# A change to a kernel

A Trainium2 kernel in raw Bass. Each change is traced through the code before it is run; then its result is given, and at the end why.

## The inputs

From the reference program:

~~~python
D_MODEL = 1024
BATCH = 1
SEQ = 256
DEPTH = 2
GRID_W = 64
CTX_LEN = 256
D_FF = ((8 * D_MODEL // 3 + 255) // 256) * 256
HALF_STEP = 0.5
N_MOD = 9
RMS_EPS = 1e-6
NEG_INF = -1e30
CONV_CH = D_MODEL // 4
CONV_K = 3
POOL_CH = D_MODEL // 4
POOL_WINDOWS = (2, 4, 8, 16)
POOL_GROUP = POOL_CH // 4
NA_HEAD_DIM = 64
NA_CH = D_MODEL // 2
NA_HEADS = NA_CH // NA_HEAD_DIM
NA_KH_MAX = 8
NA_KW = 16
NA_QC = 16
NA_KB = NA_QC + NA_KW - 1
D_MIX = CONV_CH + POOL_CH + NA_CH
OFF_B = CONV_CH
OFF_C = 2 * CONV_CH
OFF_P = 3 * CONV_CH
OFF_Q = 3 * CONV_CH + POOL_CH
OFF_K = OFF_Q + NA_CH
OFF_V = OFF_K + NA_CH
D_IN = OFF_V + NA_CH
HEAD_DIM = 64
SWA_Q_HEADS = 8
SWA_KV_HEADS = 2
SWA_WINDOW = 128
SB_HEADS = 8
SB_Q_BLOCK = 128
MOBA_HEADS = 8
MOBA_BLOCK = 256
MOBA_TOPK = 3
MOBA_Q_CHUNK = 16
BRANCH_WIDTH = 512
N_BRANCHES = 3
D_FF_2 = 2816
CONV_WIDTH = 3
ROPE_THETA = 10000.0
D_IN_2 = sum(IN_SIZES)
_drawn_inputs = setup_inputs
def setup_inputs(seed=0):
    out = dict(first_inputs(seed))
    for name, value in second_inputs(seed + 1).items():
        if name != "x":
            out[name + "_2"] = value
    return out
def setup_inputs(seed=0):
    import zlib
    import numpy as np
    out = dict(_drawn_inputs(seed))
    spreads = {}
    factors = {'b_mod': 2.696,
     'norm_g': 3.592,
     'rpb': 8.0,
     'norm_mix_2': 3.762,
     'sinks_2': 7.261,
     'norm_ffn_2': 2.798,
     'conv_b_2': 5.707,
     'norm_final_2': 2.822}
    for name, (base, spread) in spreads.items():
        noise = np.random.default_rng([zlib.crc32(name.encode()), seed]).standard_normal(out[name].shape)
        drawn = base * np.exp(spread * noise) if base else spread * noise
        out[name] = __import__('jax').numpy.asarray(drawn.astype(out[name].dtype))
    for name, factor in factors.items():
        out[name] = (out[name] * factor).astype(out[name].dtype)
    return out
~~~

## The kernel

This version passes the check below. Parts that the changes do not touch are left out, as marked.

~~~python
import concourse.bass as bass
from concourse import mybir
from contextlib import ExitStack
import numpy as np
F32 = mybir.dt.float32
F32R = mybir.dt.float32r
ALU = mybir.AluOpType
ACT = mybir.ActivationFunctionType
AX = mybir.AxisListType
P = 128
D = 1024
KD = D // P
# ... lines 13 to 15 left out
FT = DFF // P
# ... lines 17 to 22 left out
N_QKV = 30
N_GATE = 24
SWA_TILES = 6
# ... lines 26 to 30 left out
SLOTS = 4
# ... lines 32 to 39 left out
def constant_table():
# ... lines 41 to 70 left out
    at, cols = 0, {}
    for name, a in parts.items():
        cols[name] = (at, at + a.shape[1])
        at += a.shape[1]
    return np.concatenate([a.astype(np.float32) for a in parts.values()], 1), cols
# ... lines 76 to 79 left out
        self.kind, self.n, self.k, self.width, self.source, self.start = kind, n, k, width, source, start
        self.more = more
# ... lines 82 to 84 left out
def build_program(nc, x, c, ctx, c_ctx, w_mod, b_mod, norm_g, ffn_w_in, ffn_w_out, w_in, conv_w, pool_w,
# ... lines 86 to 90 left out
    at = base
    for name, size in (("x", 16 * K), ("h", 32 * K), ("g", 40 * K), ("raw", 16 * K), ("hi", 16 * K), ("lo", 16 * K),
                       ("mod", 16 * K), ("bias", 12 * K), ("vt", 9 * K + 256), ("scr", 16 * K)):
        region[name] = at
        at += size
    top = [at]
# ... lines 97 to 107 left out
    U = fixed("U", [P, N_IN, 512], F32, region["g"])
# ... lines 109 to 115 left out
    bias_t = fixed("bias_t", [P, 8, 6, 64], F32, region["bias"])
# ... lines 117 to 132 left out
    spread_copy = fixed("spread_copy", [P, S], F32, region["bias"] + 10 * K)
# ... lines 134 to 138 left out
    raw = fixed("raw", [P, SLOTS, 1024], F32, region["raw"])
# ... lines 140 to 152 left out
    k_swap = fixed("k_swap", [P, S], F32, region["bias"] + 8 * K)
    rope_t = fixed("rope_t", [P, 2, S], F32, region["bias"] + 9 * K)
# ... lines 155 to 188 left out
    assert n_row_tiles <= 6, n_rows
    vecs = small("vecs", [P, n_row_tiles * P])
    assert top[0] <= nc.sbuf_usable_end, (top[0], nc.sbuf_usable_end)
# ... lines 192 to 203 left out
    def vec(name, index, n=1):
        i = vec_at[name] + index
# ... lines 206 to 231 left out
    acc_free = sem("acc_free")
    quad_in = [sem("quad_in0"), sem("quad_in1")]
    quad_first_in = [[sem(f"quad_first_in{q}_{half}") for half in range(2)] for q in range(3)]
# ... lines 235 to 318 left out
    def gemm(kind, n, k, width, source, **more):
        ph = Phase(kind, n, k, width, source, units[0], **more)
        ph.g0 = hidden[0]
        ph.gm0 = hidden[0] - GLU_TILES
        ph.h0 = splits[0] - KD
# ... lines 324 to 327 left out
        if kind in ("glu", "conv_glu"):
            hidden[0] += n // 2
        before = [p for what, p in plan if what == "gemm"][-1:]
        ph.pend = before[0].quad0 + before[0].n // 4 - 1 if before and before[0].quads else None
# ... lines 332 to 335 left out
        if plan and plan[-1][0] == "norm" and plan[-1][1]["kind"] in ("plain", "double"):
            ph.more["raw_first"] = nm = plan[-1][1]
            nm["next"] = ph
        if plan and plan[-1][0] == "norm" and plan[-1][1].get("halves"):
            ph.more["halved"] = nm = plan[-1][1]
            nm["next"] = ph
        moving = more.get("moving", "h")
        follows_norm = bool(plan) and plan[-1][0] == "norm"
        ph.after_store = kind == "store" and bool(plan) and plan[-1][0] == "gemm" and plan[-1][1].kind == "store"
        if moving == "merged" or kind == "store" and follows_norm:
# ... lines 346 to 348 left out
        elif moving == "g" or kind in ("glu", "conv_glu") and follows_norm:
# ... lines 350 to 361 left out
        nm = dict(kind=kind, r=n_norm[0], h0=splits[0], a0=affines[0], x0=raws[0], rs0=rs_count[0],
                  sq0=sets["sq"], add0=sets["add"], set0=sets["set"], root0=sets["root"], half0=sets["half"], **more)
# ... lines 364 to 410 left out
    def ffn(width, w1, w2, seg, stats, conv_layer=None, quads_at={}, then_read={}):
        for third, tiles in enumerate(THIRDS):
            gemm("glu" if conv_layer is None else "conv_glu", 2 * tiles, KD, width,
# ... lines 414 to 419 left out
    for layer in range(DEPTH):
# ... lines 421 to 434 left out
        if last:
            gemm("store", 4, KD, S, plain_source(w_in[layer], 1024), moving="h", dst="U", f0=8, scale_first=True)
            gemm("store", 4, KD, 512, plain_source(w_in[layer], 1536), moving="h", dst="U", f0=12)
        else:
            gemm("store", 8, KD, 512, plain_source(w_in[layer], 1024), moving="h", dst="U", f0=8, scale_first=True)
        width = S if last else 512
        tiles = (16, 17, 18, 19, 6, 7, 0, 1, 4, 5, 2, 3)
        fill = gemm("fill", 12, KD, width, tile_source(w_in[layer], tiles), moving="h", dst="U", tiles=tiles,
                    widths=(512,) * 4 + (width,) * 8)
        mixed = dict(layer=layer, streams=1 if last else 2, fill=fill)
        plan.append(("mixers", mixed))
        attend = dict(block=1, layer=layer, streams=1 if last else 2, fill=fill, mixed=mixed)
# ... lines 447 to 453 left out
    for layer in range(DEPTH):
        norm("double" if layer == 0 else "plain", gain=("norm_mix", layer * KD))
        gemm("store", SWA_TILES, KD, S, plain_source(w_in_2[layer]), moving="h", dst="U2", f0=0)
        fill = gemm("fill", N_QKV - SWA_TILES + N_GATE, KD, S, plain_source(w_in_2[layer], SWA_TILES * P), moving="h", dst="U2",
                    tiles=tuple(range(SWA_TILES, N_QKV + N_GATE)), widths=(S,) * (N_QKV - SWA_TILES + N_GATE), layer=layer)
        plan.append(("attend", dict(block=2, layer=layer, streams=1, fill=fill, h0=norms[-1]["h0"])))
# ... lines 460 to 469 left out
    assert quads[0] == DEPTH * LAYER_QUADS
    counts = dict(job=0, masked=0, swa=0, inv=0, pv=0, out=0, vt=0, misc=0, sb=0, rope=0, bias=0)
    all_jobs = []
    def value_step(j, region):
        counts["pv"] += 1
        j["pv"], j["region"], j["out_free"] = counts["pv"], region, counts["out"]
    def out_step(j):
        counts["out"] += 1
        j["out"] = counts["out"]
    def new_job(what, pair, qt, layer):
        swa = what == "swa"
        counts["masked"] += what != "ctx"
        counts["swa"] += swa
        counts["inv"] += 2 if swa else 1
        n = counts["job"]
        counts["job"] += 1
        return dict(n=n, what=what, pair=pair, qt=qt, layer=layer, c0=4 * (n % 4), masked=counts["masked"],
                    swa=counts["swa"], inv=counts["inv"], first=False)
    def add_job(at, j, start, weights, turn, values):
        at(start, "scores", j)
        at(start + weights, "weights", j)
        at(start + turn, "turn", j)
        at(start + values, "values", j)
        if j["what"] != "near" or j["qt"] == 1:
# ... lines 494 to 501 stand in the diff
        def at(tick, what, arg):
            ticks.setdefault(tick, []).append((what, arg))
        tick = 0
        last_of = {}
        for q in range(at_["fill"].n):
            parts = at_["fill"].more["widths"][q] // S
            for part in range(parts):
                at(tick, "unit", (q, part, parts))
                tick += 1
# ... lines 511 to 517 stand in the diff
        for pair in range(4):
            if two:
                jobs.append(new_job("ctx", pair, 0, layer))
            jobs += [new_job("near", pair, qt, layer) for qt in range(2)]
        for m, j in enumerate(jobs):
            if two:
# ... lines 524 to 531 stand in the diff
        steps = [("mix_step", k) for k in Y_ORDER]
        items = items[:last_turn] + [("conv_in", None), ("conv_out", None)] + steps[0:1] + [items[last_turn]] + steps[1:2] + \
            [("pooled", None)] + tail + items[last_value:] + steps[2:]
        at_["jobs"] = jobs
        return items
    def block2_items(at_):
        layer = at_["layer"]
        ticks = {}
        def at(tick, what, arg):
            ticks.setdefault(tick, []).append((what, arg))
        for q in range(at_["fill"].n):
            at(q, "unit", (q, 0, 1))
        for tick, tiles in ((0, (4,)), (1, (0, 1)), (2, (2, 3)), (17, (18, 19)), (20, (22, 23)), (24, (20, 21)), (26, (24, 25))):
            r = dict(tiles=tiles, r=counts["rope"])
            counts["rope"] += 1
            at(tick, "rope", r)
            at(tick + 1, "rope_add", r)
        at(1, "swap", None)
        for tick, j in ((4, 0), (12, 1), (14, 2), (25, 3), (28, 4)):
            at(tick, "turn_v", j)
        jobs = [new_job("swa", pair, 0, layer) for pair in range(4)]
        for m, j in enumerate(jobs):
            add_job(at, j, SWA_FIRST + 2 * m, 1, 3, 4)
        sb = []
        for pair in range(4):
            z = dict(pair=pair, n=counts["sb"], first=pair == 0)
            counts["sb"] += 1
            sb.append(z)
            at(12 + pair, "sb_scores", z)
            at(16 + pair // 2, "sb_log", z)
            at(19 + pair, "sb_remain", z)
            at(21 + pair, "sb_values", z)
            at(21 + pair, "sb_out", z)
        moba = [new_job("moba", pair, 0, layer) for pair in range(4)]
        for m, j in enumerate(moba):
            j["first"] = m == 0
            add_job(at, j, 25 + 4 * m, 2, 3, 4)
# ... lines 569 to 575 stand in the diff
        ph["bias0"] = counts["bias"]
        if ph["block"] == 1:
            counts["bias"] += 6
            ph["items"] = block1_items(ph)
        else:
            ph["items"] = block2_items(ph)
        done, seen = [], []
        ph["vt_at"], ph["misc_at"], ph["rope_at"] = {}, {}, {}
        ph["pv0"] = counts["pv"]
        for what, arg in ph["items"]:
            if what == "values":
                if arg["what"] == "near":
                    value_step(arg, 0)
                elif arg["what"] == "ctx":
                    value_step(arg, 1)
                else:
                    value_step(arg, arg["pair"] % 2)
                done.append(arg["n"])
            elif what == "sb_values":
                value_step(arg, arg["pair"] % 2)
            elif what in ("out", "sb_out"):
                out_step(arg)
            elif what == "scores":
# ... lines 599 to 603 left out
            elif what == "rope":
# ... lines 605 to 608 left out
        assert done == sorted(done) and seen == sorted(seen)
# ... lines 610 to 613 left out
        if ph["block"] == 2:
# ... lines 615 to 620 left out
        if ph["block"] == 1:
# ... lines 622 to 625 left out
    for kind, ph in plan:
        if kind == "gemm" and ph.kind == "branch":
            ph.more["outs"] = outs
        elif kind == "mixers":
# ... lines 630 to 637 left out
            ph["unit_of"] = {f: ph["fill"].start + q + 1 for q, f in enumerate(ph["fill"].more["tiles"])}
        elif kind == "attend":
            outs = ph["outs"]
    def vt_tiles(at_, j):
        if at_["block"] == 1:
            return (16 + j,)
        return ((5,), (14, 15), (16, 17), (26, 27), (28, 29))[j]
    def vt_col(at_, j):
        return 512 * j if at_["block"] == 1 else max(0, 512 * j - S)
    def stored(at_, tile):
        ph = at_["fill"]
        tiles = ph.more["tiles"]
        return ph.start + (tiles.index(tile) + 1 if tile in tiles else 0)
# ... lines 651 to 653 left out
        what, hp = j["what"], j["pair"]
# ... lines 655 to 705 left out
        if ph.kind in ("glu",) or (m == "h" and ph.more.get("dst") == "U"):
# ... lines 707 to 717 left out
    def _(sp):
# ... lines 719 to 730 left out
        def load(ph, i, u):
# ... lines 732 to 736 left out
            sp.dma_start(raw[:, slot, 0:kk * cc].rearrange("p (k c) -> p k c", c=cc), weights).then_inc(raw_in[slot], 16)
# ... lines 738 to 744 left out
        for kind, ph in plan:
# ... lines 746 to 761 left out
            if ph.kind in ("branch", "fill"):
# ... lines 763 to 775 left out
    def _(act):
        def split_ahead(ph, u, i):
            t = ph.start + u + AHEAD + ph.stride * i
            slot = (ph.start + u + AHEAD) % SLOTS
            if isinstance(t, int) and t >= total:
                return
            act.wait_ge(raw_in[slot], 16 * ((ph.start + u + AHEAD) // SLOTS + 1) + 16 // SLOTS * ph.stride * i)
            at_least(act, acc_done, t - 3)
            act.activation(w_hi[:, slot, :], raw[:, slot, :], ACT.Copy).then_inc(hi_done, 1)
# ... lines 785 to 798 left out
        def first_split(t):
            act.wait_ge(raw_in[t], 16)
            act.activation(w_hi[:, t, :], raw[:, t, :], ACT.Copy).then_inc(hi_done, 1)
# ... lines 802 to 820 left out
        def root_half(nm, s):
            act.wait_ge(stat_done, nm["set0"] + s + 1)
            act.activation(rstd_tok[:, 2 * s:2 * s + 2], STATS[s][:, 0:2], ACT.Sqrt, scale=1.0 / D, bias=eps[:, 0:1]) \
               .then_inc(rms_done, 1)
        def high_half(nm, s, k):
            seg = nm["seg"]
            act.wait_ge(n_mul, nm["a0"] + KD * s + k + 1)
            act.activation(H_hi[:, k, s * S:s * S + S], nm["tile"][:, k, :], ACT.Identity,
                           bias=modv[:, seg, 0, k, s:s + 1]).then_inc(h_hi_done, 1)
        def residual_halves(ph):
            nm = ph.more["halves"]
            split_ahead(ph, 0, 1)
# ... lines 833 to 837 left out
            split_ahead(ph, 1, 1)
            square_half(nm, 1, 4)
            split_ahead(ph, 2, 1)
# ... lines 841 to 843 left out
            split_ahead(ph, 3, 1)
# ... lines 845 to 850 left out
            split_ahead(nm["next"], 0, 0)
            for k in range(6, KD):
                high_half(nm, 0, k)
        def act_gemm(ph):
            k = ph.kind
            squares = k == "residual" and ph.more["stats"]
            def square_after(f):
                act.wait_ge(acc_free, ph.start + f + 1)
                src = X[:, f, 0:ph.width] if ph.more["seg"] is not None else X2[:, f, :]
                nm = ph.more.get("raw_split")
                if "ends" in ph.more:
                    square(ph.more["norm_next"], f, src)
                    act.activation(T2[:, f, :], src, ACT.Copy, scale=vec("norm_final", f)).then_inc(final_gain, 1)
                    return
                square(ph.more["norm_next"], f, src, vec("final_g", f) if nm and nm["kind"] == "double" else None)
                if nm:
                    if nm["kind"] == "double":
                        act.wait_ge(gain_done, 1)
                    act.activation(XG_hi[:, f, :], src, ACT.Copy, scale=gain_of(nm, f)).then_inc(xg_hi, 1)
            width = ph.width
            if squares:
                act.activation(warm[:, ph.more["norm_next"]:ph.more["norm_next"] + 1], eps[:, 0:1], ACT.Sqrt)
            def step(i, first, last, n_units=ph.stride):
# ... lines 874 to 881 stand in the diff
                        square_after(4 * i + u - 1)
                    v = u
                    b = (ph.start + v) % 4
                    if k == "glu":
                        step_end = ph.start + ph.stride * (i + 1)
                        if v < 2:
                            act.wait_ge(acc_done, t + 1)
                            at_least(act, acc_free, step_end - ph.stride - 2 + 2 * v)
                            act.activation(sil[:, v, 0:width], bank[b][:, 0:width], ACT.Silu).then_inc(silu_done, 1)
                        else:
                            act.wait_ge(acc_free, step_end + 2 * (v - 3))
                            act.activation(G_hi[:, 2 * i + v - 2, 0:width], g32[:, v - 2, 0:width],
                                           ACT.Copy).then_inc(g_hi_done, 1)
                    elif k == "conv_glu":
                        layer, third = ph.more["layer"], ph.more["third"]
                        if u < 2 and not first:
                            hidden_hi(ph, i - 1, u)
                        f = (0 if u < 2 else FT) + third * 8 + 2 * i + u % 2
                        g = ph.g0 + 2 * i + u % 2
                        if u == 1:
                            silu_conv(ph, i, 0)
                        if u == 2:
                            silu_conv(ph, i, 1)
                        if first and "raw_first" in ph.more:
                            act.wait_ge(rs_done, ph.more["raw_first"]["rs0"] + u + 1)
# ... lines 907 to 914 left out
                        act.activation(dst[:, u % 2, 0:S], bank[b][:, 0:S], ACT.Identity,
                                       scale=vec("conv_w_2", (layer * 3 + 2) * 2 * FT + f),
                                       bias=vec("conv_b_2", layer * 2 * FT + f)).then_inc(conv0_done, 1)
# ... lines 918 to 938 left out
            if k == "conv_glu":
# ... lines 940 to 947 left out
        def act_norm_stats(nm):
# ... lines 949 to 952 left out
            if nm["kind"] == "first":
                act.wait_ge(tok_sq, 3)
                act.wait_ge(stat_done, 1)
                act.activation(rstd_tok[:, 0:4], row_sum[:, 0:4], ACT.Sqrt, scale=1.0 / D, bias=eps[:, 0:1]).then_inc(rms_done, 1)
                return
            if "next" in nm:
                split_ahead(nm["next"], 0, 0)
# ... lines 960 to 962 left out
            ins = act.activation(rstd_tok[:, 0:width // P], stat_of(nm)[:, 0:width // P], ACT.Sqrt, scale=1.0 / D, bias=eps[:, 0:1])
            if nm["kind"] == "double":
                ins = act.activation(rstd_tok[:, 2:4], rstd_tok[:, 2:4], ACT.Sqrt, scale=1.0 / D, bias=eps2[:, 0:1])
            ins.then_inc(rms_done, 1)
        def act_norm(nm):
# ... lines 968 to 975 left out
            if nm.get("halves"):
                for k in range(KD):
                    high_half(nm, 1, k)
                    if k in (2, 5) and nm["next"].width == S:
                        split_ahead(nm["next"], 1 if k == 2 else 2, 0)
                return
            if nm["kind"] == "first":
                first_split(0)
                first_split(1)
                act.wait_ge(mod_ready, 1)
                for k in range(KD):
                    act.wait_ge(n_mul, nm["a0"] + k + 1)
                    for s in range(2):
                        ins = act.activation(H_hi[:, k, s * S:s * S + S], T1[:, k, s * S:s * S + S], ACT.Identity,
                                             bias=modv[:, 0, 0, k, s:s + 1])
                    ins.then_inc(h_hi_done, 1)
                    if k == 1:
                        first_split(2)
            elif nm["kind"] == "mod":
                seg = nm["seg"]
                for k in range(KD):
                    act.wait_ge(n_mul, nm["a0"] + k + 1)
                    act.activation(H_hi[:, k, 0:S], T1[:, k, 0:S], ACT.Identity, bias=modv[:, seg, 0, k, 0:1]) \
                       .then_inc(h_hi_done, 1)
            elif nm["kind"] in ("plain", "double"):
                for k in range(KD):
                    act.wait_ge(n_mul, nm["a0"] + k + 1)
# ... lines 1003 to 1008 stand in the diff
            for j in range(2):
                act.activation(U[:, 4 + j, 0:w], U[:, j, 0:w], ACT.Copy,
                               scale=vec("conv_w", (layer * 3 + 1) * 2 + j)).then_inc(mix_act, 1)
        def act_pooled(mx):
            layer = mx["layer"]
            for s in range(mx["streams"]):
                act.wait_ge(mix_pe, mx["pe0"] + 2 * s + 2)
                for j in range(2):
                    act.activation(U[:, 6 + j, s * S:s * S + S], bank[4 + s][:, j * S:j * S + S], ACT.Copy,
                                   scale=vec("pool_scale", layer * 2 + j)).then_inc(mix_act, 1)
        def act_unit(at_, q, part, parts, split=True):
            ph = at_["fill"]
            if part == 0 and split:
                split_ahead(ph, q % 4, q // 4)
            if part == parts - 1:
                f = ph.more["tiles"][q]
                width = ph.more["widths"][q]
                src = bank[q % 2][:, 0:width]
                act.wait_ge(acc_done, ph.start + q + 1)
                if at_["block"] == 1:
                    act.activation(U[:, f, 0:width], src, ACT.Copy).then_inc(acc_free, 1)
                elif f < N_QKV:
                    act.activation(U2[:, f, :], src, ACT.Copy).then_inc(acc_free, 1)
                else:
                    act.activation(gates[:, f - N_QKV, :], src, ACT.Identity,
                                   bias=vec("b_gate", at_["layer"] * N_GATE + f - N_QKV)).then_inc(acc_free, 1)
        def act_scores(j):
            n, c0, what = j["n"], j["c0"], j["what"]
            act.wait_ge(max_done, n + 1)
            at_least(act, pt_done, n - 1)
            if j["first"]:
                act.wait_ge(pv_done, j["free_z"])
            if what == "near":
                cols = [(0, 512, 0)]
            elif what == "ctx":
                cols = [(0, S, 0), (S, 512, 1)]
            else:
                cols = [(0, P, 0), (P, 384, 1)]
            for a, b, si in cols:
                for e in range(2):
                    c = c0 + (2 * e + si if what == "ctx" else 2 * si + e)
                    ins = act.activation(probs[:, n % 2, e, a:b], score2[:, e, a:b], ACT.Exp, bias=neg_max[:, c:c + 1],
                                         accum_out=row_sum[:, c:c + 1])
            if what == "swa":
                act.wait_ge(sink_ready, j["swa"])
                ins = act.activation(sink_e[:, c0:c0 + 4], sink_e[:, c0:c0 + 4], ACT.Exp)
# ... lines 1055 to 1067 left out
        def act_sb_log(z):
            j = z["pair"]
            act.wait_ge(sb_log, z["log0"] + 8 + j)
            act.activation(sb_e[j][:, :, :], sb_e[j][:, :, :], ACT.Ln, bias=ones[:, 0:1]).then_inc(sb_log, 1)
# ... lines 1072 to 1075 left out
        def act_sigmoid(at_, i):
            ph = at_["fill"]
            act.wait_ge(acc_free, ph.start + N_QKV - SWA_TILES + 8 * i + 8)
            act.activation(gates[:, 8 * i:8 * i + 8, :], gates[:, 8 * i:8 * i + 8, :], ACT.Sigmoid).then_inc(gate_done, 1)
        def act_attend(at_):
            split, turned = set(), set()
            for what, arg in at_["items"]:
                if what == "unit":
                    act_unit(at_, *arg, split=arg[0] not in split)
                elif what == "scores":
                    if arg["what"] == "swa":
                        q = SWA_FIRST + 2 * arg["pair"]
                        split_ahead(at_["fill"], q % 4, q // 4)
# ... lines 1089 to 1109 left out
        for kind, ph in plan:
            if kind == "tokens":
                act_tokens()
            elif kind == "gemm" and ph.kind != "fill":
# ... lines 1114 to 1121 left out
    def _(dve):
        def split_ahead(ph, u, i):
            t = ph.start + u + AHEAD + ph.stride * i
            slot = (ph.start + u + AHEAD) % SLOTS
            if isinstance(t, int) and t >= total:
                return
            dve.wait_ge(hi_done, t + 1)
            dve.tensor_tensor(w_lo[:, slot, :], raw[:, slot, :], w_hi[:, slot, :].bitcast(F32),
                              ALU.subtract).then_inc(lo_done, 1)
# ... lines 1131 to 1150 left out
        def quad_sums(q, to=None):
# ... lines 1152 to 1193 left out
        def first_split(t):
            dve.wait_ge(hi_done, t + 1)
            dve.tensor_tensor(w_lo[:, t, :], raw[:, t, :], w_hi[:, t, :].bitcast(F32), ALU.subtract).then_inc(lo_done, 1)
# ... lines 1197 to 1266 left out
        def spread_raw(ph, u):
            nm = ph.more["raw_first"]
# ... lines 1269 to 1310 left out
        def residual_halves(ph):
            nm = ph.more["halves"]
            split_ahead(ph, 0, 1)
# ... lines 1314 to 1317 left out
            split_ahead(ph, 1, 1)
# ... lines 1319 to 1321 left out
            split_ahead(ph, 2, 1)
# ... lines 1323 to 1330 left out
            split_ahead(ph, 3, 1)
# ... lines 1332 to 1342 left out
            dve.wait_ge(acc_done, t + 1)
            dve.tensor_tensor(U2[:, ph.more["f0"] + u, :], bank[t % 4][:, 0:S], spread_copy[:, :], ALU.mult).then_inc(acc_free, 1)
        def dve_gemm(ph):
            k, width = ph.kind, ph.width
            nm_first = ph.more.get("raw_first")
            if nm_first:
                dve.wait_ge(rs_copied, nm_first["x0"] // KD + 1)
            if k == "residual":
                dve.wait_ge(acc_free, ph.start)
                if m_of(ph) == "merged":
                    dve.wait_ge(final_mul, KD)
                if ph.more["seg"] is not None:
                    dve.wait_ge(mod_ready, 2 * ph.more["seg"] + 2)
            def step(i, first, last, n_units=ph.stride):
                raw = first and nm_first is not None
                if raw and k == "conv_glu":
                    spread_raw(ph, 2)
                for u in range(n_units):
                    t = ph.start + u + ph.stride * i
                    if u == 0 and quad_before(ph, i, first) is not None:
                        quad_reduce(quad_before(ph, i, first))
                    if quad_now(ph, i, first) is not None:
                        early = first and k == "residual"
# ... lines 1366 to 1372 stand in the diff
                    if k == "glu":
                        if v >= 2:
                            g = ph.g0 + 2 * i + v - 2
                            dve.wait_ge(acc_done, t + 1)
                            dve.wait_ge(silu_done, g + 1)
                            at_least(dve, g_lo_done, g - 1)
                            dve.tensor_tensor(g32[:, v - 2, 0:width], bank[b][:, 0:width], sil[:, v - 2, 0:width],
                                              ALU.mult).then_inc(acc_free, 2)
                    elif k == "conv_glu":
                        layer, third = ph.more["layer"], ph.more["third"]
                        f = (0 if u < 2 else FT) + third * 8 + 2 * i + u % 2
                        dst = (sil if u < 2 else g32)[:, u % 2, 0:S]
                        m = 2 * ph.gm0 + 4 * i + u
                        if raw and u == 3:
                            spread_raw(ph, u)
                        dve.wait_ge(conv0_done, m + 1)
                        dve.scalar_tensor_tensor(dst[:, 1:S], bank[b][:, 0:S - 1],
                                                 vec("conv_w_2", (layer * 3 + 1) * 2 * FT + f), dst[:, 1:S],
                                                 ALU.mult, ALU.add).then_inc(conv1_done, 1)
                        dve.wait_ge(conv1_done, m + 1)
                        dve.scalar_tensor_tensor(dst[:, 2:S], bank[b][:, 0:S - 2],
                                                 vec("conv_w_2", layer * 3 * 2 * FT + f), dst[:, 2:S],
                                                 ALU.mult, ALU.add).then_inc(acc_free, 1)
# ... lines 1396 to 1414 left out
                    elif k == "store" and first and ph.more.get("scale_first"):
                        if not (narrow and u < 2):
                            scaled_store(ph, u)
                    elif k == "store":
# ... lines 1419 to 1421 left out
                        if raw and u > 0:
                            scaled_raw(ph, u)
                        elif not raw and nm_first is not None:
                            scaled_raw(ph, 4 * i + u)
                        elif not raw:
# ... lines 1427 to 1455 left out
        def dve_norm_stats(nm):
            r, width = nm["r"], stat_width(nm)
            if nm.get("halves"):
                diag_half(nm, 1)
                split_ahead(nm["next"], 0, 0)
                return
            if "next" in nm:
                split_ahead(nm["next"], 0, 0)
# ... lines 1464 to 1476 left out
        def dve_norm(nm):
            width, kind = nm.get("width", S), nm["kind"]
            if nm.get("halves"):
                for k in range(KD + 2):
# ... lines 1481 to 1484 left out
                    if k in (4, 7) and nm["next"].width == S:
                        u = 0 if k == 4 else 1
                        scaled_store(nm["next"], u)
                        split_ahead(nm["next"], u + 1, 0)
# ... lines 1489 to 1496 left out
                    dve.tensor_scalar(tokens_out[:, 0, fh * 512:fh * 512 + 512], bank[4 + fh][:, :], rstd_tok[:, 0:1], None,
                                      ALU.mult).then_inc(final_copy, 1)
                return
            dve.wait_ge(rstd_spread, nm["set0"] + 1)
            if kind == "mod":
                dve.wait_ge(mod_ready, 2 * nm["seg"] + 1)
                seg = nm["seg"]
                for k in range(KD + 2):
                    if k < KD:
                        dve.scalar_tensor_tensor(T1[:, k, 0:S], X[:, k, 0:S], modv[:, seg, 1, k, 0:1], STAT[:, 0:S],
                                                 ALU.mult, ALU.mult).then_inc(n_mul, 1)
                    if k >= 2:
                        dve.wait_ge(h_hi_done, nm["h0"] + k - 1)
                        dve.scalar_tensor_tensor(H_lo[:, k - 2, 0:S], T1[:, k - 2, 0:S], modv[:, seg, 0, k - 2, 0:1],
                                                 H_hi[:, k - 2, 0:S].bitcast(F32), ALU.add, ALU.subtract).then_inc(h_lo_done, 1)
            else:
                dve.tensor_copy(spread_copy[:, :], spread_of(nm)).then_inc(rs_copied, 1)
                for k in range(KD):
                    if k == 4 and nm["next"].kind == "conv_glu":
                        dve.wait_ge(rs_copied, nm["x0"] // KD + 1)
                        spread_raw(nm["next"], 0)
                        spread_raw(nm["next"], 1)
                    if k == 6 and nm["next"].kind == "store":
# ... lines 1520 to 1527 stand in the diff
                                         ALU.mult, ALU.mult).then_inc(final_mul, 1)
        def dve_conv_in(mx):
            layer, streams = mx["layer"], mx["streams"]
            w, d0 = streams * S, mx["dve0"]
            dve.wait_ge(acc_free, mx["unit_of"][5])
            dve.tensor_tensor(U[:, 0:2, 0:w], U[:, 4:6, 0:w], U[:, 0:2, 0:w], ALU.mult).then_inc(mix_dve, 1)
            for j in range(2):
                z = U[:, j, 0:w].rearrange("p (s t) -> p s t", t=S)
                y = U[:, 4 + j, 0:w].rearrange("p (s t) -> p s t", t=S)
                dve.wait_ge(mix_act, mx["act0"] + j + 1)
                dve.scalar_tensor_tensor(y[:, :, 1:S], z[:, :, 0:S - 1], vec("conv_w", layer * 6 + j), y[:, :, 1:S],
                                         ALU.mult, ALU.add).then_inc(mix_dve, 1)
                dve.wait_ge(mix_dve, d0 + 2 * j + 2)
                dve.scalar_tensor_tensor(y[:, :, 0:S - 1], z[:, :, 1:S], vec("conv_w", layer * 6 + 4 + j), y[:, :, 0:S - 1],
                                         ALU.mult, ALU.add).then_inc(mix_dve, 1)
        def dve_conv_out(mx):
            w, d0 = mx["streams"] * S, mx["dve0"]
            y = U[:, 4:6, 0:w]
            dve.wait_ge(acc_free, mx["unit_of"][3])
            dve.wait_ge(mix_dve, d0 + 5)
            dve.tensor_tensor(y, y, U[:, 2:4, 0:w], ALU.mult).then_inc(mix_dve, 1)
            dve.wait_ge(mix_dve, d0 + 6)
            dve.tensor_copy(U_r[:, 0:2, 0:w], y).then_inc(mix_dve, 1)
# ... lines 1551 to 1568 left out
        def dve_turn_v(at_, j):
            w = P * (4 if at_["block"] == 1 else 2 * len(vt_tiles(at_, j)))
# ... lines 1571 to 1664 left out
            dve.scalar_tensor_tensor(sb_z[:, z["pair"], :, :], score2[:, :, 0:384], SCALE, mask, ALU.mult, ALU.add) \
# ... lines 1666 to 1677 left out
        def dve_attend(at_):
            for what, arg in at_["items"]:
                if what == "unit":
# ... lines 1681 to 1683 left out
                    if part == 0:
                        split_ahead(at_["fill"], q % 4, q // 4)
# ... lines 1686 to 1691 left out
                elif what == "bias":
# ... lines 1693 to 1696 left out
                elif what == "rope":
# ... lines 1698 to 1716 left out
        for kind, ph in plan:
# ... lines 1718 to 1722 left out
            elif kind == "gemm" and ph.kind != "fill":
                dve_gemm(ph)
                if "raw_first" in ph.more and ph.more["raw_first"]["kind"] == "double":
# ... lines 1726 to 1733 left out
    def _(pool):
# ... lines 1735 to 1776 left out
        def pool_gemm(ph):
            k, width = ph.kind, ph.width
            if k in ("glu", "conv_glu"):
# ... lines 1780 to 1800 left out
        def pool_mixers(mx):
# ... lines 1802 to 1809 left out
            for s in range(streams):
# ... lines 1811 to 1824 left out
                assert n[0] == mx["q_pool"][s]
# ... lines 1826 to 1840 left out
        for kind, ph in plan:
            if kind == "gemm" and ph.kind != "fill":
# ... lines 1843 to 1847 left out
            elif kind == "attend":
                if ph["block"] == 1:
# ... lines 1850 to 1854 left out
                else:
                    for what, arg in ph["items"]:
                        if what == "rope":
                            pool_rope(arg)
    @blk.tensor
    def _(pe):
# ... lines 1861 to 1940 left out
        def step_halved(ph):
            nm = ph.more["halved"]
# ... lines 1943 to 2024 left out
        def pe_gemm(ph):
# ... lines 2026 to 2029 left out
            def step(i, first, last, n_units=ph.stride):
                raw = ph.more.get("raw_first") if first or ph.kind == "store" else None
                if ph.kind == "branch":
                    xh, xl = O_hi, O_lo
                elif raw:
# ... lines 2035 to 2037 left out
                for u in range(n_units):
# ... lines 2039 to 2046 left out
                    if joint and u == 0 and raw:
                        raw_units(ph, joint, raw)
# ... lines 2049 to 2114 left out
            elif "raw_first" in ph.more and n4 > 2:
# ... lines 2116 to 2122 left out
            elif "halved" in ph.more:
# ... lines 2124 to 2135 left out
        def after_raw(ph, i):
            return "raw_first" in ph.more and ph.kind != "store" and isinstance(i, int) and i == 1
# ... lines 2138 to 2160 left out
        def pe_spread(nm):
# ... lines 2162 to 2167 left out
            elif nm["kind"] != "final":
                spread_read.append((acc_free, nm["next"].start + 4))
        def pe_norm_stats(nm):
            if "next" not in nm:
# ... lines 2172 to 2188 left out
                      .then_inc(mix_pe, 1)
        def pe_mix_step(at_, k):
            ph, mx = at_["after"], at_["mixed"]
            if k >= 4:
                pe.wait_ge(o_done, at_["pair_out"][k - 4])
            elif k >= 2:
                pe.wait_ge(mix_split, 2 * mx["layer"] + 2)
            else:
                pe.wait_ge(mix_dve, mx["mix_end"])
            first, last = k == Y_ORDER[0], k == Y_ORDER[-1]
            if first:
                pe.wait_ge(acc_free, ph.start)
            for v in range(Y_JOINT):
                b = (ph.start + v) % 4
                if first:
                    pe.wait_ge(lo_done, ph.start + v + 1)
                ins = y_product(ph, bank[b], b, k, first, last)
                if last:
                    ins.then_inc(acc_done, 1)
        def pe_unit(at_, q, part, parts):
            ph = at_["fill"]
            t = ph.start + q
            width = ph.more["widths"][q]
# ... lines 2212 to 2218 stand in the diff
                wh, wl = (w[:, t % SLOTS, k * P:k * P + P] for w in (w_hi, w_lo))
                o = bank[q % 2][:, 0:width]
                pe.matmul(o, wh, xh[:, k, 0:width], start=k == 0, stop=False)
                pe.matmul(o, wl, xh[:, k, 0:width], start=False, stop=False)
                ins = pe.matmul(o, wh, xl[:, k, 0:width], start=False, stop=k == KD - 1)
            if part == parts - 1:
                ins.then_inc(acc_done, 1)
        def pe_turn_v(at_, j):
            src = U if at_["block"] == 1 else U2
            tiles = vt_tiles(at_, j)
            pe.wait_ge(acc_free, stored(at_, tiles[-1]))
            at_least(pe, misc_read, at_["misc_at"]["v", j])
            col = 0
            for tile in tiles:
                for tb in range(4 if at_["block"] == 1 else 2):
                    ins = pe.transpose(MISC[:, col:col + P], src[:, tile, tb * P:tb * P + P], ident)
                    col += P
            ins.then_inc(vt_t, 1)
        def pe_rope(at_, r):
            w, t0 = len(r["tiles"]), r["tiles"][0]
            pe.wait_ge(acc_free, stored(at_, r["tiles"][-1]))
            at_least(pe, misc_read, at_["misc_at"]["r", r["r"]])
            pe.matmul(MISC[:, 0:w * S], rot, U2[:, t0:t0 + w, :], start=True, stop=True).then_inc(rope_pe, 1)
        def pe_scores(at_, j):
# ... lines 2243 to 2249 stand in the diff
            else:
                pe.wait_ge(rope_dve, max(at_["rope_at"][18 + pair], at_["rope_at"][22 + pair]))
            if what == "near":
                segs = [(j["qt"] * P, 0, 512, 0)]
            elif what == "ctx":
                segs = [(S, 0, S, S), (S + P, S, 512, S)]
            else:
                segs = [(0, 0, P, 0), (P, P, 384, 0)]
            for q0, a, b, k0 in segs:
                for e in range(2):
                    rows_ = slice(HD * e, HD * e + HD)
                    if at_["block"] == 1:
                        q, kk = U[rows_, 8 + pair, q0:q0 + P], U[rows_, 12 + pair, k0:k0 + b - a]
                    elif what == "swa":
                        q = U2[rows_, pair, q0:q0 + P]
                        kk = (U2[rows_, 4, 0:b - a] if pair // 2 == e else k_swap[rows_, 0:b - a])
                    else:
                        q, kk = U2[rows_, 18 + pair, q0:q0 + P], U2[rows_, 22 + pair, 0:b - a]
                    ins = pe.matmul(score2[:, e, a:b], q, kk, start=True, stop=True)
            ins.then_inc(sc_done, 1)
        def pe_turn(at_, j):
            n, what = j["n"], j["what"]
            pe.wait_ge(p_ready, n + 1)
# ... lines 2273 to 2307 left out
        def pe_sb_scores(at_, z):
            j = z["pair"]
            pe.wait_ge(acc_free, max(stored(at_, 6 + j), stored(at_, 10 + j)))
# ... lines 2311 to 2317 left out
                    ins = pe.matmul(score2[:, e, a:b], U2[rows_, 10 + j, k0:k0 + P], U2[rows_, 6 + j, q0:q0 + b - a],
                                    start=True, stop=True)
            ins.then_inc(sb_scores, 1)
        def pe_sb_remain(at_, z):
            pe.wait_ge(sb_soft, z["n"] + 1)
            if z["first"]:
                pe.wait_ge(pt_copy, z["free_scores"])
            else:
                pe.wait_ge(sb_diff, z["n"])
            for e in range(2):
                x_ = sb_e[z["pair"]][:, e, :]
                pe.matmul(turn2[:, e, 0:S], tri, x_[:, 0:S], start=True, stop=False)
                pe.matmul(turn2[:, e, P:S], ones[:, :], x_[:, S:384], start=False, stop=True)
                ins = pe.matmul(turn2[:, e, S:384], tri, x_[:, S:384], start=True, stop=True)
            ins.then_inc(sb_remain, 1)
        def pe_sb_values(at_, z):
            j = z["pair"]
            pe.wait_ge(sb_weight, z["n"] + 1)
            at_least(pe, o_done, z["out_free"])
            pe.wait_ge(misc_read, at_["misc_at"]["v", 1 + j // 2] + 1)
            o = out_cols(z)
            for i, (v0, a, b, q0, q1) in enumerate((((1 + j) * S, 0, S, 0, S), ((1 + j) * S + P, S, 384, P, S))):
                for e in range(2):
                    ins = pe.matmul(o[HD * e:HD * e + HD, q0:q1], vt[:, v0 + HD * e:v0 + HD * e + HD], sb_z[:, j, e, a:b],
# ... lines 2342 to 2349 stand in the diff
                elif what == "turn_v":
                    pe_turn_v(at_, arg)
                elif what == "rope":
                    pe_rope(at_, arg)
                elif what == "scores":
                    pe_scores(at_, arg)
                elif what == "turn":
                    pe_turn(at_, arg)
                elif what == "values":
                    pe_values(at_, arg)
                elif what == "sb_scores":
                    pe_sb_scores(at_, arg)
                elif what == "sb_remain":
                    pe_sb_remain(at_, arg)
                elif what == "sb_values":
                    pe_sb_values(at_, arg)
                elif what == "pooled":
                    pe_pooled(at_)
                elif what == "mix_step":
                    pe_mix_step(at_, arg)
        for kind, ph in plan:
            if kind == "tokens":
                pe_tokens()
            elif kind == "quads":
                pe_quads()
            elif kind == "gemm" and ph.kind != "fill":
# ... lines 2376 to 2384 left out
def kernel(**inputs):
# ... lines 2386 to 2394 left out
    for name, a in arrays.items():
# ... lines 2396 to 2400 left out
~~~

## The check

Each version is built for the chip and then run in the instruction-level simulator with its race detector on. The run must end, and the outputs must be finite and agree with the reference within bounds. A version can fail by a data race, a semaphore race, a deadlock, NaN or inf, wrong values, a read of memory that it has not written, or a refusal by the build. The simulator fills memory that was never written with NaN and refuses most reads of bytes that still belong to an earlier tile. The race detector takes semaphore waits and drains, with what follows from them, as order. Queue order serves between TensorE's matmuls and transposes, except in the row-tile case below; on another engine it does not order a compute instruction's write after an earlier compute instruction's read, whatever the distance. It also counts as data races, when nothing orders them, two engines on one PSUM bank and 32-partition quadrant, reads included; two matmuls from different row tiles of one tiling mode into one bank and quadrant; and two Pool instructions in which different Q7 cores both read or both write the same 16 partitions, the cores being counted from each operand's start partition. A wait on an engine's compute instruction covers its earlier compute instructions. Most reads of SBUF or PSUM bytes last written under another tensor's name are refused, padding included.

## Change 1, to the kernel above

~~~diff
--- before.py
+++ after.py
@@ -494,8 +494,10 @@
             at(start + values, "out", j)
     IN_TICK = ("values", "sb_values", "weights", "turn", "scores", "sb_scores", "sb_log", "sb_remain", "out", "sb_out",
                "rope_add", "swap", "rope", "turn_v", "bias", "conv_in", "conv_out", "sigmoid", "unit")
-    def ordered(ticks):
-        return [item for tick in sorted(ticks) for item in sorted(ticks[tick], key=lambda item: IN_TICK.index(item[0]))]
+    def ordered(ticks, out_early=False):
+        def rank(item):
+            return IN_TICK.index("values") + 0.5 if out_early and item[0] == "out" else IN_TICK.index(item[0])
+        return [item for tick in sorted(ticks) for item in sorted(ticks[tick], key=rank)]
     def block1_items(at_):
         two, layer = at_["streams"] == 2, at_["layer"]
         ticks = {}
@@ -511,7 +513,7 @@
             last_of[at_["fill"].more["tiles"][q]] = tick - 1
         end = tick
         for j in range(6):
-            at(j // 3, "bias", j)
+            at(j // 3 if two else 0, "bias", j)
         for j in range(4):
             at(3 + 2 * j, "turn_v", j)
         jobs = []
@@ -524,8 +526,8 @@
                 add_job(at, j, 2 * m, 1, 3, 4)
             else:
                 late = m < 7
-                add_job(at, j, 2 + 12 * m // 7, 1, 2 + late, 3 + late)
-        items = ordered(ticks)
+                add_job(at, j, 2 + 12 * m // 7 if m else 1, 1, 2 + late, 3 + late)
+        items = ordered(ticks, out_early=not two)
         last_turn = max(i for i, item in enumerate(items) if item[0] == "turn")
         last_value = max(i for i, item in enumerate(items) if item[0] == "values")
         tail = items[last_turn + 1:last_value]
@@ -569,7 +571,9 @@
         for i, tick in enumerate((42, 44, 48)):
             at(tick, "sigmoid", i)
         at_["jobs"], at_["sb"] = jobs + moba, sb
-        return ordered(ticks)
+        items = ordered(ticks)
+        assert [what for what, _ in items[:2]] == ["rope", "unit"]
+        return [items[1], items[0]] + items[2:]
     for kind, ph in plan:
         if kind != "attend":
             continue
@@ -874,8 +878,8 @@
                 for u in range(n_units):
                     t = ph.start + u + ph.stride * i
                     ahead = 0 if not first else 3 if "halved" in ph.more and width == S else \
-                        2 if "raw_first" in ph.more and k == "store" else \
-                        1 if "raw_first" in ph.more or "halved" in ph.more else 0
+                        3 if "raw_first" in ph.more and k == "store" else \
+                        2 if "raw_first" in ph.more else 1 if "halved" in ph.more else 0
                     if u >= ahead:
                         split_ahead(ph, u, i)
                     if squares and not (first and u == 0):
@@ -1003,6 +1007,8 @@
                     act.activation(H2_hi[:, k, :], T2[:, k, :], ACT.Copy).then_inc(h_hi_done, 1)
                     if k == 2 and nm["next"].kind == "store":
                         split_ahead(nm["next"], 1, 0)
+                    if k == 5:
+                        split_ahead(nm["next"], 2 if nm["next"].kind == "store" else 1, 0)
         def act_conv(mx):
             layer, w = mx["layer"], mx["streams"] * S
             act.wait_ge(mix_dve, mx["dve0"] + 1)
@@ -1366,7 +1372,7 @@
                         for part in {0: (0, 1), 1: ()}.get(u, (u,)) if early else (u,):
                             quad_products(quad_now(ph, i, first), part)
                     narrow = first and "halved" in ph.more and width == S
-                    if u >= (3 if narrow else 2 if raw and k == "store" else 1 if first and (raw or "halved" in ph.more) else 0):
+                    if u >= (3 if narrow or raw and k == "store" else 2 if raw else 1 if first and "halved" in ph.more else 0):
                         split_ahead(ph, u, i)
                     v = u
                     b = (ph.start + v) % 4
@@ -1520,8 +1526,11 @@
                         dve.wait_ge(rs_copied, nm["x0"] // KD + 1)
                         scaled_raw(nm["next"], 0)
                         split_ahead(nm["next"], 1, 0)
+                        split_ahead(nm["next"], 2, 0)
                     src = X[:, k, 0:S] if kind == "double" else X2[:, k, :]
                     dve.scalar_tensor_tensor(T2[:, k, :], src, gain_of(nm, k), spread_of(nm), ALU.mult, ALU.mult).then_inc(n_mul, 1)
+                if nm["next"].kind == "conv_glu":
+                    split_ahead(nm["next"], 1, 0)
         def dve_renorm():
             for k in range(KD):
                 dve.scalar_tensor_tensor(X2[:, k, :], X[:, k, 0:S], vec("final_g", k), STAT[:, 0:S],
@@ -2212,7 +2221,7 @@
             xh, xl = (H_hi, H_lo) if at_["block"] == 1 else (H2_hi, H2_lo)
             if part == 0:
                 pe.wait_ge(lo_done, t + 1)
-                pe.wait_ge(acc_free, ph.start + max(q - 1, 0))
+                pe.wait_ge(acc_free, ph.start + (q - 1 if q > 0 else -3 if at_["block"] == 1 else -1))
             for k in range(KD // parts * part, KD // parts * (part + 1)):
                 if at_["block"] == 2 and q == 0:
                     pe.wait_ge(h_lo_done, at_["h0"] + k + 1)
@@ -2243,7 +2252,7 @@
             n, pair, what = j["n"], j["pair"], j["what"]
             at_least(pe, exp_done, n)
             if at_["block"] == 1:
-                pe.wait_ge(acc_free, stored(at_, 8 + pair))
+                pe.wait_ge(acc_free, at_["fill"].start - 3 + pair)
             elif what == "swa":
                 pe.wait_ge(rope_dve, max(at_["rope_at"][pair], at_["rope_at"][4]))
                 pe.wait_ge(k_swap_done, j["layer"] + 1)
@@ -2342,8 +2351,6 @@
                                     start=i == 0, stop=i == 1)
             ins.then_inc(pv_done, 1)
         def pe_attend(at_):
-            if at_["block"] == 2:
-                pe.wait_ge(acc_free, at_["fill"].start)
             for what, arg in at_["items"]:
                 if what == "unit":
                     pe_unit(at_, *arg)
~~~

### Trace

1. Hunks in order.
- `ordered` gains `out_early`, which ranks "out" just after "values".
- `block1_items`: with one stream all six "bias" items go to tick 0.
- One-stream job m=0 starts at tick 1 instead of 2, and `out_early=not two` is passed.
- `block2_items`: the first two items are swapped to unit, rope.
- ACT `step`: `ahead` becomes 3 (raw store), 2 (other raw), 1 (halved).
- ACT norm: one more `split_ahead` at k == 5 (`hi_done`, `w_hi`).
- DVE `step`: matching thresholds. DVE norm: extra splits of unit 2 (store) and unit 1 (conv_glu) (`lo_done`, `w_lo`).
- `pe_unit`: the q=0 `acc_free` threshold drops from `ph.start` to start-3 (block 1) or start-1 (block 2).
- `pe_scores`, block 1: threshold becomes fill.start - 3 + pair.
- `pe_attend`, block 2: the opening wait `acc_free >= fill.start` is removed.

2. Item order. In block 2, tick 0 holds `unit (0,0,1)` and the rope of tile 4; IN_TICK places rope before unit, so the assertion holds and the swap gives unit, rope. In block 1 with one stream, "out" of a job shares its tick with its "values" and now follows it at once. PE does the values from a turn of an earlier tick, so an engine doing the out first waits on nothing queued behind it. Job starts are 1, 3, 5, ...; values ticks stay ascending, so `done == sorted(done)` holds.

3. Split counts. For a raw store, the norm path on ACT splits u=0 (stats), 1 (k==2) and 2 (k==5), and the gemm begins at u=3. DVE splits 0, then 1 and 2 at k==6, then starts at 3. For conv_glu both do 0 and 1, then start at 2. Each tile is split once, in order.

4. Can the new k==5 split deadlock? ACT needs `n_mul` 6 at k=5, and DVE has issued k=0..5 before its k==6 splits, so DVE's `hi_done` wait is served. ACT also waits `acc_done >= t - 3`. `first_split(0)`, `(1)` and `(2)` ahead of the first GEMM suggest AHEAD = 3, which makes this start+2 for unit 2. Raw units read XG rather than H2, and their first tiles are already split; the lines of `raw_units` are left out. No cycle appears in the printed lines.

5. `pe_scores` data. Store unit s writes tile 8+s, and fill.start = store start + 8 (in the last layer the two stores of 4 also give 8). Pair 0 needs tiles 8 and 12, five units, which is count fill.start-3. Pair 3 needs tile 15, count fill.start. The data counts are exact, provided every increment counted is a store's.

6. PSUM banks at q=0. Stores use bank t % 4 and fill uses bank q % 2. In block 1, with fill.start a multiple of 4, bank 0 was last used by unit start-4, so count start-3 frees it. Bank 1 was used by start-3, and q=1 waits start. In block 2, six store tiles precede the fill; with store start a multiple of 4, bank 0 belongs to start-2, so count start-1 is right. The threshold is again exact if only store increments are counted. The banks of `score2` are left out.

7. Who increments `acc_free`? Stores do so on DVE: `dve.tensor_tensor(U2[:, ph.more["f0"] + u, :], ... ALU.mult).then_inc(acc_free, 1)`. Fill units do so on ACT: `act.activation(U2[:, f, :], src, ACT.Copy).then_inc(acc_free, 1)`. Is the first ACT increment still ordered after the last DVE one? Formerly PE waited for `fill.start` before unit 0, so ACT's `acc_done >= ph.start + q + 1` implied all stores.

8. Block 1, two streams. Job 0 has scores at tick 0 and weights at tick 1. Unit 0 has two parts, and its ACT copy is at tick 1, where "weights" ranks before "unit". If the weights item runs `act_scores` on ACT (its dispatch is left out), `act.wait_ge(max_done, n + 1)` comes first. DVE issues that max after all its stores, and a wait on it covers them. ACT's unit-0 increment is then ordered. This case closes.

9. Block 1, one stream. Job 0 has scores at tick 1 and weights at tick 2. The unit-0 copy is at tick 1, before the weights. PE unit 0 needed `acc_free >= start-3` and `lo_done >= start+1`. DVE makes that lo about three units earlier, before its last three stores. ACT's split_ahead for unit 0 waits `raw_in`, `acc_done` and nothing of DVE in the printed lines. So, if the weights item runs `act_scores` on ACT as step 8 supposes, ACT's increment for unit 0 is unordered with DVE's for units start-3, start-2 and start-1. PE's next unit, q=1 at tick 2, waits `acc_free >= start`. On that supposition the value can be reached by DVE's last store, or by DVE's last-but-one plus ACT's unit 0. Different increments could then meet the wait.

10. Block 2. PE order is unit 0 (wait start-1), then rope r=0 with `pe.wait_ge(acc_free, stored(at_, 4))` = start. Outstanding are the DVE store of unit start-1 (tile 5) and ACT's copy of unit 0 (tile 6). ACT's items begin with this same unit, `split_ahead(ph, 0, 0)` and then `acc_done >= start + 1`. Neither follows DVE's store of tile 5. PE's `lo_done >= start+1` comes from a DVE split some units earlier. So `acc_free >= start` can be met by ACT's increment while tile 5 is not stored.

11. Is anything harmed besides the count? Rope reads only tile 4, covered by start-1. `turn_v` 0 reads tile 5 at tick 4 on a wait of `stored(5)` = start, a count no longer tied to DVE's store of tile 5. By then job waits may tie it down: job 0 scores wait `rope_dve`, which follows the stores on DVE. With real durations (24 matmuls of unit 0 against one short DVE op) the values probably come out right, but the order of the two increments is by time only and no semaphore gives it.

12. Does another wait restore order in block 2? The removed `pe.wait_ge(acc_free, at_["fill"].start)` did, and so did the old threshold of `pe_unit` at q=0, which the change lowers. `h_lo_done >= h0 + k + 1` belongs to H2_lo, whose writes are left out; if DVE made those after the stores it would order them. H2_lo needs only T2 and H2_hi, so it may come from any engine, and the printed lines do not settle this. It cannot help block 1, one stream, where `pe_unit` makes no such wait.

13. Weighing. Split counts, bank thresholds and item order hold. The first rope of block 2 leaves one semaphore incremented by DVE and ACT without order ahead of a PE wait, and so does the one-stream fill of block 1 (q=1 waiting start) if step 8's supposition about the left-out dispatch holds. This depends on missing order rather than timing, so it should be flagged on every schedule. The first failure expected is a semaphore race on `acc_free`. Left-out lines that order ACT behind DVE are the remaining doubt.

Verdict before the run: it fails with a semaphore race (chance of passing: 27 in 100).

### Result

The version failed with a semaphore race.

~~~text
SemaphoreRace: Activation (I-4277) increments semaphore 119:acc_free from 334 to 335 and is not ordered after PE (I-22409)'s wait for it >= 334, which can be met by DVE (I-10456) (incremented it to 334) and also by this update: on hardware the wait may pass after either.
~~~

## Trying a fix

Step 10 found it: 334 is block 2's fill.start, DVE's store of tile 5 reaches it, PE's rope waits for it, and Activation's unit-0 copy makes 335. One ACT wait for fill.start orders that copy behind the stores, and also covers step 9's block 1 case.

~~~diff
--- before.py
+++ after.py
@@ -1031,4 +1031,6 @@
                 width = ph.more["widths"][q]
                 src = bank[q % 2][:, 0:width]
+                if q == 0:
+                    act.wait_ge(acc_free, ph.start)
                 act.wait_ge(acc_done, ph.start + q + 1)
                 if at_["block"] == 1:
~~~

Before its first increment ACT now waits until DVE has made every store increment, so each PE wait up to fill.start has one fixed meaning, and PE keeps its early start. DVE's stores precede its fill items and need nothing that ACT queues later, so a deadlock is unlikely. A hidden race on a PSUM bank or on the earlier weight splits remains possible, since several of those lines are left out. Chance of passing: 77 in 100.

The patched version passed the check.

The run confirms that one ACT wait at `q == 0` closes the reported race; nothing was run on a chip. It cures the fault by real order and gives up the overlap of ACT's unit-0 copy with DVE's outstanding stores. That 334 is `fill.start` and that the rope holds the named wait are inferences. Block 1 gets the wait too, though no run tested it alone, and with two streams step 8 likely had that order already.

## Why change 1 failed

An increment that a wait did not count, but that could meet it in place of a counted one, must be ordered after that wait, or after the increments that the wait counted; ACT's unit-0 increment was ordered after neither. Before the change, the opening wait of `pe_attend` put unit 0 of block 2 behind all the stores. ACT's copy follows unit 0 through `acc_done`, so it followed the stores as well. The same held in block 1 through the old threshold of `pe_unit`.

On a chip the wait could really pass early. Rope 0 reads only tile 4, already stored at `fill.start - 1`; whether a later wait for `fill.start` lets PE overwrite bank 1 before DVE reads it depends on left-out `misc_at` values. Harm is unclear.

The trace in hindsight. The verdict was right, and steps 7 and 10 decided it. Step 11 is incomplete: unit q=1 also waits for start and writes bank 1, which the store of unit start-1 (333 % 4 = 1) used. The result settles step 12's doubt for this place: no left-out wait orders ACT's increment behind that PE wait or behind DVE's last store. It speaks against step 9's one-stream case, which came earlier in the run and was not reported; the patched version has the new wait there too. Steps 4, 6, 9 and 10 rested on guesses about AHEAD, split timing or start being a multiple of 4, step 8 on a left-out dispatch, and step 11's "no semaphore gives it" on left-out waits.

To carry over. When a wait on a semaphore that two engines increment is removed or lowered, check that each increment a wait does not count is still ordered after that wait or after the increments it counts (here, ACT's first after DVE's last); exact data and bank counts are not enough.
